# Two-sided SBUF pool placement, and the feed-forward block run in two hidden-dimension halves

A Trainium2 kernel in Tile, reviewed for correctness before it was run.

## The reference

~~~python
import jax, jax.numpy as jnp
from jax import lax
import numpy as np
D_MODEL = 2048
BATCH = 1
SEQ = 256
DEPTH = 1
MEM_TOKENS = 256
HEAD_DIM = 64
N_Q_HEADS = 16
N_KV_HEADS = 4
Q_PER_KV = N_Q_HEADS // N_KV_HEADS
ATTN_WIDTH = N_Q_HEADS * HEAD_DIM
KV_WIDTH = N_KV_HEADS * HEAD_DIM
WINDOW = 128
BLOCK = 128
ROPE_THETA = 10000.0
CONV_WIDTH = 1024
CONV_K = 3
X_HEADS = 4
X_HEAD_DIM = 128
X_WIDTH = X_HEADS * X_HEAD_DIM
FFN_HIDDEN = -(-(8 * D_MODEL) // (3 * 256)) * 256
EPS = 1e-6
IN_SIZES = (ATTN_WIDTH, KV_WIDTH, KV_WIDTH, CONV_WIDTH, CONV_WIDTH, CONV_WIDTH, D_MODEL, D_MODEL)
IN_WIDTH = ATTN_WIDTH + 2 * KV_WIDTH + 3 * CONV_WIDTH + 2 * D_MODEL
kernel_name = "hybrid_gated_swa_shortconv_xattn_block"
def rms_norm(x, g):
    xf = x.astype(jnp.float32)
    y = xf * lax.rsqrt(jnp.mean(xf * xf, axis=-1, keepdims=True) + EPS)
    return (y * g.astype(jnp.float32)).astype(x.dtype)
def rope(x, positions):
    half = HEAD_DIM // 2
    inv_freq = ROPE_THETA ** (-jnp.arange(half, dtype=jnp.float32) / half)
    ang = positions.astype(jnp.float32)[:, None] * inv_freq[None, :]
    cos = jnp.cos(ang)[None, :, None, :]
    sin = jnp.sin(ang)[None, :, None, :]
    xf = x.astype(jnp.float32)
    x1, x2 = xf[..., :half], xf[..., half:]
    out = jnp.concatenate([x1 * cos - x2 * sin, x2 * cos + x1 * sin], axis=-1)
    return out.astype(x.dtype)
def _with_prev_block(t):
    pad = [(0, 0)] * t.ndim
    pad[1] = (1, 0)
    prev = jnp.pad(t, pad)[:, :-1]
    return jnp.concatenate([prev, t], axis=2)
def sliding_window_attention(q, k, v, sinks):
    b, t = q.shape[0], q.shape[1]
    nb = t // BLOCK
    qb = q.reshape(b, nb, BLOCK, N_KV_HEADS, Q_PER_KV, HEAD_DIM)
    kband = _with_prev_block(k.reshape(b, nb, BLOCK, N_KV_HEADS, HEAD_DIM))
    vband = _with_prev_block(v.reshape(b, nb, BLOCK, N_KV_HEADS, HEAD_DIM))
    scale = HEAD_DIM ** -0.5
    s = jnp.einsum('bnqhgd,bnkhd->bnhgqk', qb, kband).astype(jnp.float32) * scale
    blk = jnp.arange(nb)[:, None]
    q_pos = blk * BLOCK + jnp.arange(BLOCK)[None, :]
    k_pos = (blk - 1) * BLOCK + jnp.arange(2 * BLOCK)[None, :]
    diff = q_pos[:, :, None] - k_pos[:, None, :]
    valid = (diff >= 0) & (diff < WINDOW) & (k_pos[:, None, :] >= 0)
    s = jnp.where(valid[None, :, None, None, :, :], s, -jnp.inf)
    sink = sinks.astype(jnp.float32).reshape(N_KV_HEADS, Q_PER_KV)[None, None, :, :, None, None]
    m = jnp.maximum(jnp.max(s, axis=-1, keepdims=True), sink)
    p = jnp.exp(s - m)
    p = p / (jnp.sum(p, axis=-1, keepdims=True) + jnp.exp(sink - m))
    o = jnp.einsum('bnhgqk,bnkhd->bnqhgd', p.astype(v.dtype), vband)
    return o.reshape(b, t, ATTN_WIDTH)
def short_gated_conv(z, gate_b, gate_c, conv_w):
    t = z.shape[1]
    cz = gate_c * z
    zp = jnp.pad(cz, ((0, 0), (CONV_K - 1, 0), (0, 0)))
    y = conv_w[0] * zp[:, 0:t]
    for j in range(1, CONV_K):
        y = y + conv_w[j] * zp[:, j:j + t]
    return gate_b * y
def cross_attention(u, mem_n, w_xq, w_xkv, w_xo):
    b, t = u.shape[0], u.shape[1]
    q = (u @ w_xq).reshape(b, t, X_HEADS, X_HEAD_DIM)
    kv = mem_n @ w_xkv
    k = kv[..., :X_WIDTH].reshape(b, -1, X_HEADS, X_HEAD_DIM)
    v = kv[..., X_WIDTH:].reshape(b, -1, X_HEADS, X_HEAD_DIM)
    s = jnp.einsum('bthd,bmhd->bhtm', q, k).astype(jnp.float32) * (X_HEAD_DIM ** -0.5)
    p = jax.nn.softmax(s, axis=-1)
    o = jnp.einsum('bhtm,bmhd->bthd', p.astype(v.dtype), v).reshape(b, t, X_WIDTH)
    return o @ w_xo
def setup_inputs(seed: int = 0) -> dict:
    key = jax.random.key(seed)
    ks = jax.random.split(key, 20)
    f32 = jnp.float32
    def w(k, shape, fan_in):
        return jax.random.normal(k, shape, f32) * (fan_in ** -0.5)
    def gain(k, shape):
        return 1.0 + 0.01 * jax.random.normal(k, shape, f32)
    return {
        "x": jax.random.normal(ks[0], (BATCH, SEQ, D_MODEL), f32),
        "mem": jax.random.normal(ks[1], (BATCH, MEM_TOKENS, D_MODEL), f32),
        "g_mix": gain(ks[2], (DEPTH, D_MODEL)),
        "w_in": w(ks[3], (DEPTH, D_MODEL, IN_WIDTH), D_MODEL),
        "conv_w": w(ks[4], (DEPTH, CONV_K, CONV_WIDTH), CONV_K),
        "attn_sinks": 0.5 * jax.random.normal(ks[5], (DEPTH, N_Q_HEADS), f32),
        "w_attn_proj": w(ks[6], (DEPTH, ATTN_WIDTH, D_MODEL), ATTN_WIDTH),
        "w_conv_proj": w(ks[7], (DEPTH, CONV_WIDTH, D_MODEL), CONV_WIDTH),
        "w_mix_out": w(ks[8], (DEPTH, D_MODEL, D_MODEL), D_MODEL),
        "g_xattn": gain(ks[9], (DEPTH, D_MODEL)),
        "g_mem": gain(ks[10], (DEPTH, D_MODEL)),
        "w_xq": w(ks[11], (DEPTH, D_MODEL, X_WIDTH), D_MODEL),
        "w_xkv": w(ks[12], (DEPTH, D_MODEL, 2 * X_WIDTH), D_MODEL),
        "w_xo": w(ks[13], (DEPTH, X_WIDTH, D_MODEL), X_WIDTH),
        "g_ffn": gain(ks[14], (DEPTH, D_MODEL)),
        "w_ffn_in": w(ks[15], (DEPTH, D_MODEL, 2 * FFN_HIDDEN), D_MODEL),
        "w_ffn_out": w(ks[16], (DEPTH, FFN_HIDDEN, D_MODEL), FFN_HIDDEN),
        "g_final": gain(ks[17], (D_MODEL,)),
    }
def reference(x, mem, g_mix, w_in, conv_w, attn_sinks, w_attn_proj, w_conv_proj, w_mix_out,
              g_xattn, g_mem, w_xq, w_xkv, w_xo, g_ffn, w_ffn_in, w_ffn_out, g_final):
    b, t = x.shape[0], x.shape[1]
    positions = jnp.arange(t, dtype=jnp.int32)
    split_points = np.cumsum(IN_SIZES)[:-1].tolist()
    h = x
    for l in range(DEPTH):
        u = rms_norm(h, g_mix[l])
        proj = u @ w_in[l]
        q, k, v, z, gb, gc, gate_a, gate_c = jnp.split(proj, split_points, axis=-1)
        q = rope(q.reshape(b, t, N_Q_HEADS, HEAD_DIM), positions)
        k = rope(k.reshape(b, t, N_KV_HEADS, HEAD_DIM), positions)
        v = v.reshape(b, t, N_KV_HEADS, HEAD_DIM)
        y_attn = sliding_window_attention(q, k, v, attn_sinks[l]) @ w_attn_proj[l]
        y_conv = short_gated_conv(z, gb, gc, conv_w[l]) @ w_conv_proj[l]
        merged = jax.nn.sigmoid(gate_a) * y_attn + jax.nn.sigmoid(gate_c) * y_conv
        h = h + merged @ w_mix_out[l]
        u = rms_norm(h, g_xattn[l])
        mem_n = rms_norm(mem, g_mem[l])
        h = h + cross_attention(u, mem_n, w_xq[l], w_xkv[l], w_xo[l])
        u = rms_norm(h, g_ffn[l])
        hid = u @ w_ffn_in[l]
        h = h + (jax.nn.silu(hid[..., :FFN_HIDDEN]) * hid[..., FFN_HIDDEN:]) @ w_ffn_out[l]
    return rms_norm(h, g_final)
_drawn_inputs = setup_inputs
def setup_inputs(seed=0):
    import zlib
    import numpy as np
    out = dict(_drawn_inputs(seed))
    spreads = {}
    factors = {'g_mix': 5.835,
     'attn_sinks': 200.0,
     'g_xattn': 64.0,
     'g_mem': 64.0,
     'g_ffn': 200.0,
     'g_final': 179.84}
    for name, (base, spread) in spreads.items():
        noise = np.random.default_rng([zlib.crc32(name.encode()), seed]).standard_normal(out[name].shape)
        drawn = base * np.exp(spread * noise) if base else spread * noise
        out[name] = __import__('jax').numpy.asarray(drawn.astype(out[name].dtype))
    for name, factor in factors.items():
        out[name] = (out[name] * factor).astype(out[name].dtype)
    return out
~~~

## The kernel before

This version passed the check below.

~~~python
from contextlib import ExitStack, nullcontext
import numpy as np
import concourse.bass as bass
import concourse.tile as tile
from concourse import mybir
from concourse.masks import make_identity
from concourse._compat import with_exitstack
F32 = mybir.dt.float32
F32R = mybir.dt.float32r
AF = mybir.ActivationFunctionType
ALU = mybir.AluOpType
AX = mybir.AxisListType
PSUM = bass.MemoryType.PSUM
P = 128
D = 2048
T = 256
NT = T // P
KD = D // P
HD = 64
NH = 16
NKV = 4
AW = NH * HD
KVW = NKV * HD
CW = 1024
KC = CW // P
XH = 4
XHD = 128
XW = XH * XHD
FF = 5632
KF = FF // P
EPS = 1e-6
C = 512
NK = 2
NEG = -3.0e38
@with_exitstack
def hybrid_block(ctx, tc, a, out):
    nc = tc.nc
    const = ctx.enter_context(tc.tile_pool(name="const", bufs=1))
    xp = ctx.enter_context(tc.tile_pool(name="xp", bufs=1))
    wp = ctx.enter_context(tc.tile_pool(name="wp", bufs=2))
    sp = ctx.enter_context(tc.tile_pool(name="sp", bufs=3))
    tiny = ctx.enter_context(tc.tile_pool(name="tiny", bufs=4))
    acc = ctx.enter_context(tc.tile_pool(name="acc", bufs=5, space=PSUM))
    tps = ctx.enter_context(tc.tile_pool(name="tps", bufs=3, space=PSUM))
    def split(hi, lo, src):
        nc.scalar.copy(hi, src)
        nc.vector.tensor_tensor(out=lo, in0=src, in1=hi.bitcast(F32), op=ALU.subtract)
    def rows_kp(W):
        v = W.rearrange("(k p) n -> p k n", p=P)
        return lambda k0, n: v[:, k0:k0 + n, :]
    def rows_pk(W, m):
        v = W.rearrange("(c p k) n -> c p k n", p=P, k=m)
        return lambda k0, n: v[k0 // m][:, k0 % m:k0 % m + n, :]
    pending = []
    def weights(W, kt, c0, cols, hooks, lead=0):
        tiles = list(range(lead)) + list(range(lead, kt, NK))
        for i, k0 in enumerate(tiles):
            for f in (hooks or {}).get(k0, ()):
                f()
            if i:
                for _ in range(-(-len(pending) // min(len(tiles) - i, C // P))):
                    next(pending.pop(0), None)
            n = 1 if k0 < lead else min(NK, kt - k0)
            raw = wp.tile([P, NK, C], F32, tag="raw", name="raw", bufs=5)
            nc.sync.dma_start(raw[:, :n, :cols], W(k0, n)[:, :, c0:c0 + cols])
            hi = wp.tile([P, NK, C], F32R, tag="whi", name="whi", bufs=3)
            lo = wp.tile([P, NK, C], F32R, tag="wlo", name="wlo", bufs=3)
            split(hi[:, :n, :cols], lo[:, :n, :cols], raw[:, :n, :cols])
            yield k0, n, hi, lo
    def gemm_ft(W, kt, X, c0, evac, cols=C, hooks=None):
        nm = cols // P
        ps = [acc.tile([P, C], F32, tag="acc", name="acc") for _ in range(nm)]
        for k0, n, hi, lo in weights(W, kt, c0, cols, hooks):
            for m in range(nm):
                ms = slice(m * P, (m + 1) * P)
                for k in range(n):
                    kk = k0 + k
                    nc.tensor.matmul(
                        ps[m], lhsT=hi[:, k, ms], rhs=X[:, kk].rearrange("p s t -> p (s t)"),
                        start=(kk == 0), stop=False,
                    )
                    nc.tensor.matmul(
                        ps[m][:, :T], lhsT=lo[:, k, ms], rhs=X[:, kk, 0, :],
                        start=False, stop=(kk == kt - 1),
                    )
        steps = []
        for m in range(nm):
            t2 = sp.tile([P, T], F32, tag="half", name="half")
            nc.scalar.copy(t2, ps[m][:, T:])
            steps.append(evac(m, ps[m][:, :T], t2))
            next(steps[-1])
        pending.extend(steps)
    def gemm_tf(W, kt, X, c0, evac, cols=C, hooks=None, last=1, lead=0, head=1):
        ps = [acc.tile([P, C], F32, tag="acc", name="acc") for _ in range(NT)]
        def part(t, k0, n, hi, lo):
            tsl = slice(t * P, (t + 1) * P)
            o = ps[t][:, :cols]
            for k in range(n):
                kk = k0 + k
                xh, xl = X[:, kk, 0, tsl], X[:, kk, 1, tsl]
                nc.tensor.matmul(o, lhsT=xh, rhs=hi[:, k, :cols], start=(kk == 0), stop=False)
                nc.tensor.matmul(o, lhsT=xh, rhs=lo[:, k, :cols], start=False, stop=False)
                nc.tensor.matmul(o, lhsT=xl, rhs=hi[:, k, :cols], start=False, stop=(kk == kt - 1))
        held = []
        for i, wt in enumerate(weights(W, kt, c0, cols, hooks, lead)):
            held.append(wt)
            if i + 1 < head or kt - NK * last < wt[0] + wt[1] < kt:
                continue
            end = held[-1][0] + held[-1][1] == kt
            with tc.manual_schedule(engines={mybir.EngineType.PE}) if end and last > 1 else nullcontext():
                for t in range(NT):
                    for w in held:
                        part(t, *w)
                    if end:
                        evac(t, ps[t][:, :cols])
            held = []
    def add(out_, p0, p1):
        nc.vector.tensor_tensor(out=out_, in0=p0, in1=p1, op=ALU.add)
    ident = const.tile([P, P], F32, name="ident")
    make_identity(nc, ident)
    warm = const.tile([P, 1], F32, name="warm")
    nc.gpsimd.memset(warm, 0.0)
    nc.scalar.activation(warm, warm, AF.Square)
    mhalf = const.tile([P, NT], F32, name="mhalf")
    nc.gpsimd.memset(mhalf, -0.5)
    ones = const.tile([P, P], F32, name="ones")
    nc.gpsimd.memset(ones, 1.0)
    def gain(n, m):
        o = const.tile([P, KD], F32, name=n)
        if m == KD:
            nc.sync.dma_start(o, a[n][0].rearrange("(p k) -> p k", k=m))
        else:
            nc.sync.dma_start(o.rearrange("p (c k) -> p c k", k=m), a[n][0].rearrange("(c p k) -> p c k", p=P, k=m))
        return o
    g_mix = gain("g_mix", KD)
    heat = tps.tile([P, C], F32, tag="tp", name="heat")
    for i in range(20):
        nc.tensor.matmul(heat[:, :P], lhsT=ident, rhs=ident, start=True, stop=True)
    mask = const.tile([P, 2, P], F32, name="mask")
    nc.gpsimd.memset(mask, 0.0)
    nc.gpsimd.affine_select(
        out=mask[:, 1, :], in_=mask[:, 1, :], compare_op=ALU.is_ge, fill=NEG,
        base=0, pattern=[[-1, P]], channel_multiplier=1,
    )
    nc.gpsimd.affine_select(
        out=mask[:, 0, :], in_=mask[:, 0, :], compare_op=ALU.is_gt, fill=NEG,
        base=0, pattern=[[1, P]], channel_multiplier=-1,
    )
    def sumsq(src, ss):
        junk = sp.tile([P, C], F32, tag="junk", name="junk", bufs=1)
        nc.scalar.activation(junk, src, AF.Square, accum_out=ss)
    def rstd_sum(ss):
        s1 = tiny.tile([P, NT], F32, tag="s1sum", name="s1sum")
        nc.vector.tensor_reduce(s1, ss, axis=AX.X, op=ALU.add)
        return rstd_from(s1)
    def rstd_from(ss):
        n = ss.shape[1]
        ms = tiny.tile([P, n], F32, tag=f"ms{n}", name="ms")
        nc.vector.tensor_scalar(ms, ss, 1.0 / D, EPS, op0=ALU.mult, op1=ALU.add)
        r = tiny.tile([P, n], F32, tag=f"rstd{n}", name="rstd")
        nc.gpsimd.tensor_tensor(out=r, in0=ms, in1=mhalf[:, :n], op=ALU.pow)
        return r
    Q = 32
    NJ = T // Q
    sel = const.tile([P, Q], F32, name="sel")
    nc.gpsimd.tensor_tensor(out=sel, in0=ident[:, 0:Q], in1=ident[:, Q:2 * Q], op=ALU.add)
    for i in (2, 3):
        nc.gpsimd.tensor_tensor(out=sel, in0=sel, in1=ident[:, i * Q:(i + 1) * Q], op=ALU.add)
    def feat(stage, m, k0, n, kx, g, X, j0=0, nj=NJ):
        nt = nj * Q
        xt = sp.tile([P, n, nt], F32, tag="xt", name="xt", bufs=2)
        v = stage.rearrange("p j (a k) -> p k j a", k=m)
        for k in range(n):
            nc.vector.transpose(xt[:, k, :].rearrange("p (j b) -> p j b", b=Q), v[:, k0 + k, j0:j0 + nj, :])
        high_low([xt[:, k, :] for k in range(n)], kx, g, X, slice(j0 * Q, j0 * Q + nt))
    def high_low(srcs, kx, g, X, tsl=slice(0, T)):
        for k, src in enumerate(srcs):
            gk = g[:, kx + k:kx + k + 1]
            xh, xl = X[:, kx + k, 0, tsl], X[:, kx + k, 1, tsl]
            nc.scalar.activation(xh, src, AF.Copy, scale=gk)
            nc.vector.scalar_tensor_tensor(
                out=xl, in0=src, scalar=gk, in1=xh.bitcast(F32), op0=ALU.mult, op1=ALU.subtract)
    def stage_in(stage, src, i, j0=0, nj=NJ, eng=nc.sync):
        v = src.rearrange("(j b) (i f) -> i b j f", b=Q, i=P // Q)
        eng.dma_start(stage[Q * i:Q * (i + 1), j0:j0 + nj, :], v[i][:, j0:j0 + nj, :])
    def stage_rms(stage, name):
        ss = tiny.tile([P, NJ], F32, tag="ssj", name="ssj")
        for j in range(NJ):
            sumsq(stage[:, j, :], ss[:, j:j + 1])
        z = sp.tile([P, NJ, Q], F32, tag="rw", name="z", bufs=2)
        nc.vector.tensor_tensor(
            out=z, in0=ss.unsqueeze(2).broadcast_to([P, NJ, Q]), in1=sel.unsqueeze(1).broadcast_to([P, NJ, Q]),
            op=ALU.mult)
        ps = tps.tile([P, T], F32, tag="tp", name="ssp")
        nc.tensor.matmul(ps, lhsT=ones, rhs=z.rearrange("p j b -> p (j b)"), start=True, stop=True)
        w = sp.tile([P, NT, P], F32, tag="rw", name="w", bufs=2)
        nc.vector.tensor_tensor(
            out=w, in0=ps.rearrange("p (t n) -> p t n", n=P), in1=ident.unsqueeze(1).broadcast_to([P, NT, P]),
            op=ALU.mult)
        s1 = tiny.tile([P, NT], F32, tag="s1sum", name="s1sum")
        nc.vector.tensor_reduce(s1, w, axis=AX.X, op=ALU.add)
        r = rstd_from(s1)
        return r, spread(r, name)
    def bounce(c, st, eng=nc.sync):
        hd = dp.tile([T, C], F32, tag="hd", name="hd")
        eng.dma_start(hd.rearrange("(t p) f -> p t f", p=P), h[:, :, c * C:(c + 1) * C])
        for i in range(P // Q):
            stage_in(st, hd, i, eng=eng)
    def spread(r, name):
        rB = const.tile([P, T], F32, tag="rB", name=name, bufs=2)
        tp = tps.tile([P, T], F32, tag="tp", name="tp")
        for t in range(NT):
            w = sp.tile([P, P], F32, tag="rw", name="rw", bufs=2)
            nc.vector.tensor_scalar(w, ones, r[:, t:t + 1], None, op0=ALU.mult)
            nc.tensor.transpose(tp[:, t * P:(t + 1) * P], w, ident)
        nc.vector.tensor_copy(rB, tp)
        return rB
    def scale(o, rB):
        nc.vector.tensor_tensor(out=o, in0=o, in1=rB, op=ALU.mult)
    with ExitStack() as ph:
        mp = ph.enter_context(tc.tile_pool(name="mp", bufs=1))
        ap_ = ph.enter_context(tc.tile_pool(name="ap", bufs=2))
        W = rows_pk(a["w_in"][0], KD)
        x0 = mp.tile([P, NJ, C], F32, tag="x0", name="x0")
        X1 = xp.tile([P, KD, 2, T], F32R, tag="X", name="X1")
        HJ = NJ // 2
        def x_in(th):
            for i in range(P // Q):
                stage_in(x0, a["x"][0], i, th * HJ, HJ)
        def x_feat(k0, th):
            feat(x0, KD, k0, 2, k0, g_mix, X1, th * HJ, HJ)
        first = {k: [lambda k=k: feat(x0, KD, k, 2, k, g_mix, X1)] for k in range(4, KD, 2)}
        first[0] = [lambda: x_in(0), lambda: x_feat(0, 0), lambda: x_feat(2, 0)]
        first[1] = [lambda: x_in(1), lambda: x_feat(0, 1), lambda: x_feat(2, 1)]
        q_sb = mp.tile([P, NT, AW], F32, tag="sc", name="q_sb")
        k_sb = mp.tile([P, NT, KVW], F32, tag="k_sb", name="k_sb")
        v_sb = mp.tile([P, NT, KVW], F32, tag="v_sb", name="v_sb")
        def evac_q(c):
            def evac(t, p):
                if not r0:
                    r0.extend(stage_rms(x0, "r0B"))
                nc.scalar.activation(q_sb[:, t, c * C:(c + 1) * C], p, AF.Copy, scale=r0[0][:, t:t + 1])
            return evac
        r0 = []
        gemm_tf(W, KD, X1, 0, evac_q(0), hooks=first, lead=4, head=2)
        NR = 3 * KC
        rows = const.tile([NR, P], F32, name="rows")
        nc.sync.dma_start(rows, a["conv_w"][0].rearrange("j (r c) -> (j r) c", c=P))
        cols_ps = tps.tile([P, C], F32, tag="tp", name="cols_ps")
        nc.tensor.transpose(cols_ps[:, :NR], rows, ident[:NR, :NR])
        colv = const.tile([P, NR], F32, name="colv")
        nc.vector.tensor_copy(colv, cols_ps[:, :NR])
        rope = const.tile([P, NT, 2, HD // 2], F32, name="rope")
        nc.sync.dma_start(rope, a["rope_table"].rearrange("(t p) s d -> p t s d", p=P))
        sink = const.tile([P, NH], F32, name="sink")
        nc.sync.dma_start(sink, a["attn_sinks"].broadcast_to([P, NH]))
        g_x, g_mem, g_ffn = gain("g_xattn", C // P), gain("g_mem", KD), gain("g_ffn", C // P)
        gemm_tf(W, KD, X1, C, evac_q(1))
        def evac_kv(t, p):
            nc.scalar.activation(k_sb[:, t, :], p[:, :KVW], AF.Copy, scale=r0[0][:, t:t + 1])
            nc.scalar.activation(v_sb[:, t, :], p[:, KVW:], AF.Copy, scale=r0[0][:, t:t + 1])
        gemm_tf(W, KD, X1, AW, evac_kv)
        sa = mp.tile([P, KD, T], F32, tag="sa", name="sa")
        def rotary(s_sb, nh):
            for t in range(NT):
              for h0 in range(0, nh, 8):
                n8 = min(8, nh - h0)
                v = s_sb[:, t, h0 * HD:(h0 + n8) * HD].rearrange("p (h s d) -> p h s d", s=2, d=HD // 2)
                x1, x2 = v[:, :, 0, :], v[:, :, 1, :]
                cs = rope[:, t:t + 1, 0, :].broadcast_to([P, n8, HD // 2])
                sn = rope[:, t:t + 1, 1, :].broadcast_to([P, n8, HD // 2])
                tm = [sa[:, i, :].rearrange("p (h d) -> p h d", d=HD // 2)[:, :n8, :] for i in range(4)]
                tt = nc.gpsimd.tensor_tensor
                tt(out=tm[0], in0=x1, in1=cs, op=ALU.mult)
                tt(out=tm[1], in0=x2, in1=sn, op=ALU.mult)
                tt(out=tm[2], in0=x2, in1=cs, op=ALU.mult)
                tt(out=tm[3], in0=x1, in1=sn, op=ALU.mult)
                tt(out=x1, in0=tm[0], in1=tm[1], op=ALU.subtract)
                tt(out=x2, in0=tm[2], in1=tm[3], op=ALU.add)
        rotary(k_sb, NKV)
        rotary(q_sb, NH)
        yc = mp.tile([P, KC, 2, T], F32R, tag="yc", name="yc")
        for c in range(CW // C):
            zts = []
            def evac_z(m, p0, p1, zts=zts):
                if not zts:
                    zts.append(mp.tile([P, C // P, T], F32, tag="zt", name="zt"))
                zt = zts[0]
                add(zt[:, m, :], p0, p1)
                yield
                scale(zt[:, m, :], r0[1])
                scale(zt[:, m, :], r0[1])
            gemm_ft(W, KD, X1, AW + 2 * KVW + c * C, evac_z)
            def evac_c(m, p0, p1, c=c, zts=zts):
                zt = zts[0]
                cz = mp.tile([P, T + 2], F32, tag="cz", name="cz", bufs=4)
                nc.vector.memset(cz[:, 0:2], 0.0)
                add(cz[:, 2:], p0, p1)
                yield
                nc.vector.tensor_tensor(out=cz[:, 2:], in0=cz[:, 2:], in1=zt[:, m, :], op=ALU.mult)
                mm = c * (C // P) + m
                w = [colv[:, j * KC + mm:j * KC + mm + 1] for j in range(3)]
                y = zt[:, m, :]
                nc.vector.tensor_scalar(y, cz[:, 0:T], w[0], None, op0=ALU.mult)
                for j in (1, 2):
                    nc.vector.scalar_tensor_tensor(
                        out=y, in0=cz[:, j:j + T], scalar=w[j], in1=y, op0=ALU.mult, op1=ALU.add)
            gemm_ft(W, KD, X1, AW + 2 * KVW + 2 * CW + c * C, evac_c)
            def evac_b(m, p0, p1, c=c, zts=zts):
                zt = zts[0]
                mm = c * (C // P) + m
                s = sp.tile([P, T], F32, tag="s1", name="s1", bufs=4)
                add(s, p0, p1)
                yield
                scale(s, r0[1])
                nc.vector.tensor_tensor(out=s, in0=s, in1=zt[:, m, :], op=ALU.mult)
                split(yc[:, mm, 0, :], yc[:, mm, 1, :], s)
            gemm_ft(W, KD, X1, AW + 2 * KVW + CW + c * C, evac_b)
        qT = mp.tile([P, NH // 2, T], F32, tag="qT", name="qT")
        kT = mp.tile([P, 2, NKV // 2, T], F32, tag="kT", name="kT")
        ks_sb = mp.tile([P, NT, KVW], F32, tag="ks_sb", name="ks_sb")
        oT = mp.tile([P, AW // P, 2, T], F32R, tag="x0", name="oT")
        def qk_T():
            kv = k_sb.rearrange("p t (a b d) -> p t a b d", b=2, d=HD)
            kw = ks_sb.rearrange("p t (a b d) -> p t a b d", b=2, d=HD)
            for b in range(2):
                nc.gpsimd.tensor_copy(kw[:, :, :, b, :], kv[:, :, :, 1 - b, :])
            for sw, src in enumerate((k_sb, ks_sb)):
                tp = tps.tile([P, 2, T], F32, tag="tp", name="tp")
                for i in range(2):
                    for t in range(NT):
                        nc.tensor.transpose(tp[:, i, t * P:(t + 1) * P], src[:, t, i * P:(i + 1) * P], ident)
                nc.vector.tensor_copy(kT[:, sw], tp)
            for i in range(0, NH // 2, 2):
                tp = tps.tile([P, 2, T], F32, tag="tp", name="tp")
                for j in range(2):
                    for t in range(NT):
                        nc.tensor.transpose(
                            tp[:, j, t * P:(t + 1) * P], q_sb[:, t, (i + j) * P:(i + j + 1) * P], ident)
                nc.vector.tensor_copy(qT[:, i:i + 2, :], tp)
        pr = {}
        def scores(g):
            kv = g
            p_sb = ap_.tile([P, 4, 3, P], F32, tag="p_sb", name="p_sb")
            mx = tiny.tile([P, 2, 4], F32, tag="mx", name="mx")
            for t in range(NT):
                nk = t + 1
                sps = [tps.tile([P, 2, nk, P], F32, tag="tp", name="sps") for _ in range(2)]
                for j in range(2):
                    for par in range(2):
                        b = 64 * par
                        sw = 0 if par == kv % 2 else 1
                        hh = 4 * kv + 2 * j + par
                        nc.tensor.matmul(
                            sps[par][:, j].rearrange("p a b -> p (a b)"),
                            lhsT=qT[b:b + 64, hh // 2, t * P:(t + 1) * P],
                            rhs=kT[b:b + 64, sw, kv // 2, 0:nk * P],
                            start=True, stop=True,
                        )
                for par in range(2):
                    for j in range(2):
                        nc.vector.scalar_tensor_tensor(
                            out=p_sb[:, 2 * j + par, t:2 * t + 1, :], in0=sps[par][:, j], scalar=HD ** -0.5,
                            in1=mask[:, 2 - nk:2, :], op0=ALU.mult, op1=ALU.add)
                nc.vector.tensor_reduce(
                    mx[:, t, :], p_sb[:, :, t:2 * t + 1, :].rearrange("p j a b -> p j (a b)"),
                    axis=AX.X, op=ALU.max)
            skb = sink[:, 4 * kv:4 * kv + 4].unsqueeze(1).broadcast_to([P, 2, 4])
            nm = tiny.tile([P, 2, 4], F32, tag="nm", name="nm")
            nc.vector.tensor_tensor(out=mx, in0=mx, in1=skb, op=ALU.max)
            nc.vector.tensor_scalar(nm, mx, -1.0, None, op0=ALU.mult)
            es = tiny.tile([P, 2, 4], F32, tag="es", name="es")
            nc.vector.tensor_tensor(out=es, in0=skb, in1=mx, op=ALU.subtract)
            nc.scalar.activation(es, es, AF.Exp)
            sm = tiny.tile([P, 2, 4], F32, tag="sm", name="sm")
            for t in range(NT):
                for j in range(4):
                    blk = p_sb[:, j, t:2 * t + 1, :]
                    nc.scalar.activation(blk, blk, AF.Exp, bias=nm[:, t, j:j + 1], accum_out=sm[:, t, j:j + 1])
            nc.vector.tensor_tensor(out=sm, in0=sm, in1=es, op=ALU.add)
            nc.vector.reciprocal(sm, sm)
            for t in range(NT):
                for j in range(4):
                    blk = p_sb[:, j, t:2 * t + 1, :]
                    nc.vector.tensor_scalar(blk, blk, sm[:, t, j:j + 1], None, op0=ALU.mult)
            pr[g] = p_sb
        pT = {}
        def probs_T(g):
            p_sb = pr.pop(g)
            pt = ap_.tile([P, 3, 4, P], F32, tag="pt", name="pt", bufs=1)
            for b in range(3):
                tp = tps.tile([P, 4, P], F32, tag="tp", name="tp")
                for j in range(4):
                    nc.tensor.transpose(tp[:, j, :], p_sb[:, j, b, :], ident)
                nc.scalar.copy(pt[:, b], tp)
            pT[g] = pt
        def values(g):
            pt = pT.pop(g)
            vs = slice(g * HD, (g + 1) * HD)
            for t in range(NT):
                ops = tps.tile([P, 2, P], F32, tag="tp", name="ops")
                for par in range(2):
                    for kb in range(t + 1):
                        nc.tensor.matmul(
                            ops[64 * par:64 * par + 64],
                            lhsT=v_sb[:, kb, vs], rhs=pt[:, t + kb, par::2, :],
                            start=(kb == 0), stop=(kb == t),
                        )
                sl = slice(t * P, (t + 1) * P)
                split(oT[:, 2 * g:2 * g + 2, 0, sl], oT[:, 2 * g:2 * g + 2, 1, sl], ops)
        sc = mp.tile([P, KD, T], F32, tag="sc", name="sc")
        steps = {
            0: [qk_T], 1: [lambda: scores(0)], 2: [lambda: probs_T(0), lambda: scores(1)],
            3: [lambda: values(0), lambda: probs_T(1), lambda: scores(2)],
            4: [lambda: values(1), lambda: probs_T(2), lambda: scores(3)],
            5: [lambda: values(2), lambda: probs_T(3)], 6: [lambda: values(3)],
        }
        i = 0
        for dst, base in ((sa, AW + 2 * KVW + 3 * CW), (sc, AW + 2 * KVW + 3 * CW + D)):
            for c in range(D // C):
                hooks = {4 * j + 2: [f] for j, f in enumerate(steps.get(i, ()))}
                i += 1
                def evac_g(m, p0, p1, c=c, dst=dst):
                    o = dst[:, c * (C // P) + m, :]
                    add(o, p0, p1)
                    yield
                    scale(o, r0[1])
                    nc.scalar.activation(o, o, AF.Sigmoid)
                gemm_ft(W, KD, X1, base + c * C, evac_g, hooks=hooks)
        MG = xp.tile([P, KD, 2, T], F32R, tag="X", name="MG")
        for c in range(D // C):
            def evac_a(m, p0, p1, c=c):
                mm = c * (C // P) + m
                s = sp.tile([P, T], F32, tag="s1", name="s1", bufs=4)
                add(s, p0, p1)
                yield
                nc.vector.tensor_tensor(out=sa[:, mm, :], in0=s, in1=sa[:, mm, :], op=ALU.mult)
            def evac_m(m, p0, p1, c=c):
                mm = c * (C // P) + m
                s = sp.tile([P, T], F32, tag="s1", name="s1", bufs=4)
                add(s, p0, p1)
                yield
                nc.vector.tensor_tensor(out=s, in0=s, in1=sc[:, mm, :], op=ALU.mult)
                nc.vector.tensor_tensor(out=s, in0=s, in1=sa[:, mm, :], op=ALU.add)
                split(MG[:, mm, 0, :], MG[:, mm, 1, :], s)
            gemm_ft(rows_kp(a["w_attn_proj"][0]), AW // P, oT, c * C, evac_a)
            gemm_ft(rows_kp(a["w_conv_proj"][0]), KC, yc, c * C, evac_m)
        while pending:
            next(pending.pop(0), None)
    def residual(c, ss, r=None):
        def evac(t, p):
            o = h[:, t, c * C:(c + 1) * C]
            if r is None:
                nc.vector.tensor_tensor(out=o, in0=p, in1=o, op=ALU.add)
            else:
                nc.vector.scalar_tensor_tensor(
                    out=o, in0=p, scalar=r[:, t:t + 1], in1=o, op0=ALU.mult, op1=ALU.add)
            sumsq(o, ss[:, t, c:c + 1])
        return evac
    hp = ctx.enter_context(tc.tile_pool(name="hp", bufs=1))
    dp = ctx.enter_context(tc.tile_pool(name="dp", bufs=2, space=bass.MemoryType.DRAM))
    h = hp.tile([P, NT, D], F32, name="h")
    with ExitStack() as ph:
        cp = ph.enter_context(tc.tile_pool(name="cp", bufs=1))
        cap = ph.enter_context(tc.tile_pool(name="cap", bufs=2))
        mem = cp.tile([P, NJ, C], F32, tag="mem", name="mem")
        xv = a["x"][0].rearrange("(t p) d -> p t d", p=P)
        XM = cp.tile([P, KD, 2, T], F32R, tag="XM", name="XM")
        X2 = xp.tile([P, KD, 2, T], F32R, tag="X", name="X2")
        ss1 = tiny.tile([P, NT, D // C], F32, tag="ssc", name="ss1")
        rm, hs = [], {}
        def h_stage(c):
            hs[c] = cp.tile([P, NJ, P], F32, tag="hst", name="hst", bufs=4)
            bounce(c, hs[c])
        def h_feat(c, k, g, X):
            feat(hs[c], C // P, k, 2, c * (C // P) + k, g, X)
        def mem_feat(k):
            feat(mem, KD, k, 2, k, g_mem, XM)
        for c in range(D // C):
            hooks = {4: [lambda: nc.gpsimd.dma_start(h[:, :, c * C:(c + 1) * C], xv[:, :, c * C:(c + 1) * C])]}
            if c < 2:
                hooks[8] = [lambda: stage_in(mem, a["mem"][0], 2 * c, eng=nc.gpsimd)]
                hooks[12] = [lambda: stage_in(mem, a["mem"][0], 2 * c + 1, eng=nc.gpsimd)]
            else:
                for i in range(4):
                    hooks[2 + 4 * i] = [lambda i=i: mem_feat((c - 2) * KD // 2 + 2 * i)]
            if c:
                hooks[4].append(lambda: h_stage(c - 1))
            if c == D // C - 1:
                hooks[4].append(lambda: rm.extend(stage_rms(mem, "rmB")))
            gemm_tf(rows_kp(a["w_mix_out"][0]), KD, MG, c * C, residual(c, ss1), hooks=hooks)
        xkT = cp.tile([P, XH, T], F32, tag="xkT", name="xkT")
        xs = cp.tile([P, NJ * C], F32, tag="mem", name="xs")
        xqT = xs[:, :XH * T].rearrange("p (h t) -> p h t", h=XH)
        xvs = xs[:, XH * T:XH * T + NT * XW].rearrange("p (t f) -> p t f", t=NT)
        xp_sb = xs[:, XH * T + NT * XW:XH * T + NT * XW + XH * NT * T].rearrange("p (h t m) -> p h t m", h=XH, t=NT)
        def evac_xk(m, p0, p1):
            add(xkT[:, m, :], p0, p1)
            yield
            scale(xkT[:, m, :], rm[1])
        hooks = {0: [lambda: h_stage(D // C - 1)]}
        for i in range(6):
            hooks[2 * i + 4] = [lambda i=i: h_feat(i // 2, i % 2 * 2, g_x, X2)]
        gemm_ft(rows_pk(a["w_xkv"][0], KD), KD, XM, 0, evac_xk, hooks=hooks)
        def evac_xq(m, p0, p1):
            add(xqT[:, m, :], p0, p1)
            yield
        HW = XW // 2
        def evac_xv(half):
            def evac(t, p):
                nc.scalar.activation(xvs[:, t, half * HW:(half + 1) * HW], p, AF.Copy, scale=rm[0][:, t:t + 1])
            return evac
        hooks = {2: [lambda: h_feat(D // C - 1, 0, g_x, X2)], 6: [lambda: h_feat(D // C - 1, 2, g_x, X2)]}
        gemm_tf(rows_pk(a["w_xkv"][0], KD), KD, XM, XW, evac_xv(0), cols=HW, hooks=hooks)
        gemm_ft(rows_pk(a["w_xq"][0], C // P), KD, X2, 0, evac_xq)
        r1 = rstd_sum(ss1)
        SC = XHD ** -0.5
        rs = tiny.tile([P, 2, NT], F32, tag="rs", name="rs")
        nc.vector.tensor_scalar(rs[:, 0, :], r1, SC, None, op0=ALU.mult)
        nc.vector.tensor_scalar(rs[:, 1, :], r1, -SC, None, op0=ALU.mult)
        mx = tiny.tile([P, XH, NT], F32, tag="xmx", name="xmx")
        sm = tiny.tile([P, XH, NT], F32, tag="xsm", name="xsm")
        pts = {}
        xo = cp.tile([P, XH, 2, T], F32R, tag="xo", name="xo")
        def xscores(hh):
            sps = tps.tile([P, NT, T], F32, tag="tp", name="sps")
            for t in range(NT):
                nc.tensor.matmul(sps[:, t], lhsT=xqT[:, hh, t * P:(t + 1) * P], rhs=xkT[:, hh, :],
                                 start=True, stop=True)
            nc.vector.tensor_reduce(mx[:, hh, :], sps, axis=AX.X, op=ALU.max)
            nc.vector.tensor_tensor(out=mx[:, hh, :], in0=mx[:, hh, :], in1=rs[:, 1, :], op=ALU.mult)
            for t in range(NT):
                nc.scalar.activation(xp_sb[:, hh, t, :], sps[:, t], AF.Exp, scale=rs[:, 0, t:t + 1],
                                     bias=mx[:, hh, t:t + 1], accum_out=sm[:, hh, t:t + 1])
            nc.vector.reciprocal(sm[:, hh, :], sm[:, hh, :])
            for t in range(NT):
                nc.vector.tensor_scalar(xp_sb[:, hh, t, :], xp_sb[:, hh, t, :], sm[:, hh, t:t + 1], None,
                                        op0=ALU.mult)
        def xprobs_T(hh):
            pt = cap.tile([P, NT, T], F32, tag="xpt", name="xpt", bufs=XH)
            tp = tps.tile([P, NT, T], F32, tag="tp", name="tp")
            for mb in range(NT):
                for t in range(NT):
                    nc.tensor.transpose(tp[:, mb, t * P:(t + 1) * P], xp_sb[:, hh, t, mb * P:(mb + 1) * P], ident)
            nc.scalar.copy(pt, tp)
            pts[hh] = pt
        def xvalues(hh):
            pt = pts[hh]
            ops = tps.tile([P, T], F32, tag="tp", name="ops")
            for mb in range(NT):
                nc.tensor.matmul(ops, lhsT=xvs[:, mb, hh * XHD:(hh + 1) * XHD], rhs=pt[:, mb, :],
                                 start=(mb == 0), stop=(mb == NT - 1))
            split(xo[:, hh, 0, :], xo[:, hh, 1, :], ops)
        hooks = {i: [lambda i=i: xscores(i // 2)] for i in range(0, 2 * XH, 2)}
        for i in range(XH):
            hooks[2 * i + 8] = [lambda i=i: xprobs_T(i)]
        hooks[12] += [lambda: xvalues(0)]
        hooks[14] += [lambda: xvalues(1)]
        gemm_tf(rows_pk(a["w_xkv"][0], KD), KD, XM, XW + HW, evac_xv(1), cols=HW, hooks=hooks)
        ss2 = tiny.tile([P, NT, D // C], F32, tag="ssc", name="ss2")
        X3 = xp.tile([P, KD, 2, T], F32R, tag="X", name="X3")
        def h_turn(c, k):
            tp = tps.tile([P, 2, T], F32, tag="tp", name="tp")
            m = C // P
            for i in range(2):
                for t in range(NT):
                    nc.tensor.transpose(
                        tp[:, i, t * P:(t + 1) * P], h[:, t, c * C + k + i:(c + 1) * C:m], ident)
            high_low([tp[:, i, :] for i in range(2)], c * m + k, g_ffn, X3)
        for c in range(D // C):
            if c:
                hooks = {0: [lambda: h_turn(c - 1, 0)], 2: [lambda: h_turn(c - 1, 2)]}
            else:
                hooks = {2: [lambda: xvalues(2), lambda: xvalues(3)]}
            gemm_tf(rows_kp(a["w_xo"][0]), XH, xo, c * C, residual(c, ss2), hooks=hooks)
    with ExitStack() as ph:
        fp = ph.enter_context(tc.tile_pool(name="fp", bufs=1))
        gT = fp.tile([P, KF, 2, T], F32R, tag="gT", name="gT")
        Wi = rows_pk(a["w_ffn_in"][0], C // P)
        r2 = []
        for c in range(FF // C):
            sts = []
            def evac_1(m, p0, p1, sts=sts):
                if not sts:
                    sts.append(fp.tile([P, C // P, T], F32, tag="st", name="st"))
                st = sts[0]
                add(st[:, m, :], p0, p1)
                yield
                if not r2:
                    r2.append(rstd_sum(ss2))
                    r2.append(spread(r2[0], "r2B"))
                scale(st[:, m, :], r2[1])
                nc.scalar.activation(st[:, m, :], st[:, m, :], AF.Silu)
            def evac_2(m, p0, p1, c=c, sts=sts):
                st = sts[0]
                mm = c * (C // P) + m
                s = sp.tile([P, T], F32, tag="s1", name="s1", bufs=4)
                add(s, p0, p1)
                yield
                nc.vector.tensor_tensor(out=s, in0=s, in1=st[:, m, :], op=ALU.mult)
                split(gT[:, mm, 0, :], gT[:, mm, 1, :], s)
            hooks = {} if c else {2: [lambda: h_turn(D // C - 1, 0)], 6: [lambda: h_turn(D // C - 1, 2)]}
            gemm_ft(Wi, KD, X3, c * C, evac_1, hooks=hooks)
            gemm_ft(Wi, KD, X3, FF + c * C, evac_2)
        ss3 = [tiny.tile([P, D // C], F32, tag=f"ss3{t}", name="ss3") for t in range(NT)]
        late = xp.tile([P, D + NT * C], F32, tag="X", name="late")
        gf = late[:, :D]
        og = [late[:, D + t * C:D + (t + 1) * C] for t in range(NT)]
        ov = out[0].rearrange("(t p) d -> p t d", p=P)
        def last_residual(c):
            def evac(t, p):
                o = h[:, t, c * C:(c + 1) * C]
                nc.vector.scalar_tensor_tensor(
                    out=o, in0=p, scalar=r2[0][:, t:t + 1], in1=o, op0=ALU.mult, op1=ALU.add)
                sumsq(o, ss3[t][:, c:c + 1])
                end = c == D // C - 1
                nc.vector.tensor_tensor(out=og[t] if end else o, in0=o, in1=gf[:, c * C:(c + 1) * C], op=ALU.mult)
                if end:
                    store(t)
            return evac
        def store(t):
            s1 = tiny.tile([P, 1], F32, tag="s13", name="s13")
            nc.vector.tensor_reduce(s1, ss3[t], axis=AX.X, op=ALU.add)
            r3 = rstd_from(s1)
            for c in range(D // C):
                o = h[:, t, c * C:(c + 1) * C]
                src = og[t] if c == D // C - 1 else o
                if c % 2:
                    nc.scalar.activation(o, src, AF.Copy, scale=r3)
                else:
                    nc.vector.tensor_scalar(o, src, r3, None, op0=ALU.mult)
                nc.sync.dma_start(ov[:, t, c * C:(c + 1) * C], o)
        for c in range(D // C):
            hooks = None if c else {8: [lambda: nc.sync.dma_start(
                gf, a["g_final"].unsqueeze(0).broadcast_to([P, D]))]}
            gemm_tf(rows_kp(a["w_ffn_out"][0]), KF, gT, c * C, last_residual(c), hooks=hooks, last=3 if c == D // C - 1 else 1)
def _rope_table():
    half = HD // 2
    inv = np.float32(10000.0) ** (-np.arange(half, dtype=np.float32) / np.float32(half))
    ang = np.arange(T, dtype=np.float32)[:, None] * inv.astype(np.float32)[None, :]
    return np.stack([np.cos(ang), np.sin(ang)], axis=1).astype(np.float32)
_INS = ["x", "mem", "g_mix", "w_in", "conv_w", "attn_sinks", "w_attn_proj", "w_conv_proj", "w_mix_out",
        "g_xattn", "g_mem", "w_xq", "w_xkv", "w_xo", "g_ffn", "w_ffn_in", "w_ffn_out", "g_final"]
def kernel(**inputs):
    import concourse.bacc as bacc
    from concourse.bass_utils import run_bass_kernel_spmd
    nc = bacc.Bacc("TRN2", target_bir_lowering=False, num_devices=1)
    arrays, aps = {}, {}
    host = {n: np.ascontiguousarray(inputs[n]) for n in _INS}
    host["rope_table"] = _rope_table()
    for n, v in host.items():
        arrays[f"in_{n}"] = v
        aps[n] = nc.dram_tensor(f"in_{n}", v.shape, mybir.dt.from_np(v.dtype), kind="ExternalInput").ap()
    out = nc.dram_tensor("out_0", (1, T, D), F32, kind="ExternalOutput").ap()
    with tile.TileContext(nc, schedule_with_timeline_sim=True) as tc:
        hybrid_block(tc, aps, out)
    r = run_bass_kernel_spmd(nc, [arrays], core_ids=[0])
    return r.results[0]["out_0"]
~~~

## The change

The change places tiles that matmuls read over a long span (oT, yc, XM, xo, gT), and x0, whose slot oT takes, in pools on the left of SBUF. Staging, scratch and elementwise tiles go in pools with `side="right"`, so that a phase's new tiles land on memory freed early by the phase before. The feed-forward block is cut into six and five chunks of 512 hidden columns. Each part fills a smaller `gT`, multiplies it by the matching rows of `w_ffn_out`, and adds the result, scaled by `r2`, into `h`. The freed space lets `gf` and `og` have their own tiles, while X3 stays resident for the second part.

~~~diff
--- before.py
+++ after.py
@@ -37,10 +37,11 @@
     nc = tc.nc
     const = ctx.enter_context(tc.tile_pool(name="const", bufs=1))
     xp = ctx.enter_context(tc.tile_pool(name="xp", bufs=1))
     wp = ctx.enter_context(tc.tile_pool(name="wp", bufs=2))
-    sp = ctx.enter_context(tc.tile_pool(name="sp", bufs=3))
-    tiny = ctx.enter_context(tc.tile_pool(name="tiny", bufs=4))
+    rp = ctx.enter_context(tc.tile_pool(name="rp", bufs=2, side="right"))
+    sp = ctx.enter_context(tc.tile_pool(name="sp", bufs=3, side="right"))
+    tiny = ctx.enter_context(tc.tile_pool(name="tiny", bufs=4, side="right"))
     acc = ctx.enter_context(tc.tile_pool(name="acc", bufs=5, space=PSUM))
     tps = ctx.enter_context(tc.tile_pool(name="tps", bufs=3, space=PSUM))
     def split(hi, lo, src):
         nc.scalar.copy(hi, src)
@@ -60,9 +61,9 @@
             if i:
                 for _ in range(-(-len(pending) // min(len(tiles) - i, C // P))):
                     next(pending.pop(0), None)
             n = 1 if k0 < lead else min(NK, kt - k0)
-            raw = wp.tile([P, NK, C], F32, tag="raw", name="raw", bufs=5)
+            raw = rp.tile([P, NK, C], F32, tag="raw", name="raw", bufs=5)
             nc.sync.dma_start(raw[:, :n, :cols], W(k0, n)[:, :, c0:c0 + cols])
             hi = wp.tile([P, NK, C], F32R, tag="whi", name="whi", bufs=3)
             lo = wp.tile([P, NK, C], F32R, tag="wlo", name="wlo", bufs=3)
             split(hi[:, :n, :cols], lo[:, :n, :cols], raw[:, :n, :cols])
@@ -217,12 +218,13 @@
         return rB
     def scale(o, rB):
         nc.vector.tensor_tensor(out=o, in0=o, in1=rB, op=ALU.mult)
     with ExitStack() as ph:
-        mp = ph.enter_context(tc.tile_pool(name="mp", bufs=1))
-        ap_ = ph.enter_context(tc.tile_pool(name="ap", bufs=2))
+        mo = ph.enter_context(tc.tile_pool(name="mo", bufs=1))
+        mp = ph.enter_context(tc.tile_pool(name="mp", bufs=1, side="right"))
+        ap_ = ph.enter_context(tc.tile_pool(name="ap", bufs=2, side="right"))
         W = rows_pk(a["w_in"][0], KD)
-        x0 = mp.tile([P, NJ, C], F32, tag="x0", name="x0")
+        x0 = mo.tile([P, NJ, C], F32, tag="x0", name="x0")
         X1 = xp.tile([P, KD, 2, T], F32R, tag="X", name="X1")
         HJ = NJ // 2
         def x_in(th):
             for i in range(P // Q):
@@ -278,9 +280,9 @@
                 tt(out=x1, in0=tm[0], in1=tm[1], op=ALU.subtract)
                 tt(out=x2, in0=tm[2], in1=tm[3], op=ALU.add)
         rotary(k_sb, NKV)
         rotary(q_sb, NH)
-        yc = mp.tile([P, KC, 2, T], F32R, tag="yc", name="yc")
+        yc = mo.tile([P, KC, 2, T], F32R, tag="yc", name="yc")
         for c in range(CW // C):
             zts = []
             def evac_z(m, p0, p1, zts=zts):
                 if not zts:
@@ -318,9 +320,9 @@
             gemm_ft(W, KD, X1, AW + 2 * KVW + CW + c * C, evac_b)
         qT = mp.tile([P, NH // 2, T], F32, tag="qT", name="qT")
         kT = mp.tile([P, 2, NKV // 2, T], F32, tag="kT", name="kT")
         ks_sb = mp.tile([P, NT, KVW], F32, tag="ks_sb", name="ks_sb")
-        oT = mp.tile([P, AW // P, 2, T], F32R, tag="x0", name="oT")
+        oT = mo.tile([P, AW // P, 2, T], F32R, tag="x0", name="oT")
         def qk_T():
             kv = k_sb.rearrange("p t (a b d) -> p t a b d", b=2, d=HD)
             kw = ks_sb.rearrange("p t (a b d) -> p t a b d", b=2, d=HD)
             for b in range(2):
@@ -456,17 +458,18 @@
                 nc.vector.scalar_tensor_tensor(
                     out=o, in0=p, scalar=r[:, t:t + 1], in1=o, op0=ALU.mult, op1=ALU.add)
             sumsq(o, ss[:, t, c:c + 1])
         return evac
-    hp = ctx.enter_context(tc.tile_pool(name="hp", bufs=1))
+    hp = ctx.enter_context(tc.tile_pool(name="hp", bufs=1, side="right"))
     dp = ctx.enter_context(tc.tile_pool(name="dp", bufs=2, space=bass.MemoryType.DRAM))
     h = hp.tile([P, NT, D], F32, name="h")
     with ExitStack() as ph:
-        cp = ph.enter_context(tc.tile_pool(name="cp", bufs=1))
-        cap = ph.enter_context(tc.tile_pool(name="cap", bufs=2))
+        co = ph.enter_context(tc.tile_pool(name="co", bufs=1))
+        cp = ph.enter_context(tc.tile_pool(name="cp", bufs=1, side="right"))
+        cap = ph.enter_context(tc.tile_pool(name="cap", bufs=2, side="right"))
         mem = cp.tile([P, NJ, C], F32, tag="mem", name="mem")
         xv = a["x"][0].rearrange("(t p) d -> p t d", p=P)
-        XM = cp.tile([P, KD, 2, T], F32R, tag="XM", name="XM")
+        XM = co.tile([P, KD, 2, T], F32R, tag="XM", name="XM")
         X2 = xp.tile([P, KD, 2, T], F32R, tag="X", name="X2")
         ss1 = tiny.tile([P, NT, D // C], F32, tag="ssc", name="ss1")
         rm, hs = [], {}
         def h_stage(c):
@@ -520,9 +523,9 @@
         nc.vector.tensor_scalar(rs[:, 1, :], r1, -SC, None, op0=ALU.mult)
         mx = tiny.tile([P, XH, NT], F32, tag="xmx", name="xmx")
         sm = tiny.tile([P, XH, NT], F32, tag="xsm", name="xsm")
         pts = {}
-        xo = cp.tile([P, XH, 2, T], F32R, tag="xo", name="xo")
+        xo = co.tile([P, XH, 2, T], F32R, tag="xo", name="xo")
         def xscores(hh):
             sps = tps.tile([P, NT, T], F32, tag="tp", name="sps")
             for t in range(NT):
                 nc.tensor.matmul(sps[:, t], lhsT=xqT[:, hh, t * P:(t + 1) * P], rhs=xkT[:, hh, :],
@@ -573,41 +576,24 @@
             else:
                 hooks = {2: [lambda: xvalues(2), lambda: xvalues(3)]}
             gemm_tf(rows_kp(a["w_xo"][0]), XH, xo, c * C, residual(c, ss2), hooks=hooks)
     with ExitStack() as ph:
-        fp = ph.enter_context(tc.tile_pool(name="fp", bufs=1))
-        gT = fp.tile([P, KF, 2, T], F32R, tag="gT", name="gT")
+        fo = ph.enter_context(tc.tile_pool(name="fo", bufs=1))
+        fp = ph.enter_context(tc.tile_pool(name="fp", bufs=1, side="right"))
         Wi = rows_pk(a["w_ffn_in"][0], C // P)
         r2 = []
-        for c in range(FF // C):
-            sts = []
-            def evac_1(m, p0, p1, sts=sts):
-                if not sts:
-                    sts.append(fp.tile([P, C // P, T], F32, tag="st", name="st"))
-                st = sts[0]
-                add(st[:, m, :], p0, p1)
-                yield
-                if not r2:
-                    r2.append(rstd_sum(ss2))
-                    r2.append(spread(r2[0], "r2B"))
-                scale(st[:, m, :], r2[1])
-                nc.scalar.activation(st[:, m, :], st[:, m, :], AF.Silu)
-            def evac_2(m, p0, p1, c=c, sts=sts):
-                st = sts[0]
-                mm = c * (C // P) + m
-                s = sp.tile([P, T], F32, tag="s1", name="s1", bufs=4)
-                add(s, p0, p1)
-                yield
-                nc.vector.tensor_tensor(out=s, in0=s, in1=st[:, m, :], op=ALU.mult)
-                split(gT[:, mm, 0, :], gT[:, mm, 1, :], s)
-            hooks = {} if c else {2: [lambda: h_turn(D // C - 1, 0)], 6: [lambda: h_turn(D // C - 1, 2)]}
-            gemm_ft(Wi, KD, X3, c * C, evac_1, hooks=hooks)
-            gemm_ft(Wi, KD, X3, FF + c * C, evac_2)
         ss3 = [tiny.tile([P, D // C], F32, tag=f"ss3{t}", name="ss3") for t in range(NT)]
-        late = xp.tile([P, D + NT * C], F32, tag="X", name="late")
-        gf = late[:, :D]
-        og = [late[:, D + t * C:D + (t + 1) * C] for t in range(NT)]
+        gf = fp.tile([P, D], F32, name="gf")
+        og = [fp.tile([P, C], F32, name=f"og{t}") for t in range(NT)]
         ov = out[0].rearrange("(t p) d -> p t d", p=P)
+        NC4 = C // P
+        bounds = [0, (FF // C + 1) // 2, FF // C]
+        def partial(c):
+            def evac(t, p):
+                o = h[:, t, c * C:(c + 1) * C]
+                nc.vector.scalar_tensor_tensor(
+                    out=o, in0=p, scalar=r2[0][:, t:t + 1], in1=o, op0=ALU.mult, op1=ALU.add)
+            return evac
         def last_residual(c):
             def evac(t, p):
                 o = h[:, t, c * C:(c + 1) * C]
                 nc.vector.scalar_tensor_tensor(
@@ -629,12 +615,42 @@
                     nc.scalar.activation(o, src, AF.Copy, scale=r3)
                 else:
                     nc.vector.tensor_scalar(o, src, r3, None, op0=ALU.mult)
                 nc.sync.dma_start(ov[:, t, c * C:(c + 1) * C], o)
-        for c in range(D // C):
-            hooks = None if c else {8: [lambda: nc.sync.dma_start(
-                gf, a["g_final"].unsqueeze(0).broadcast_to([P, D]))]}
-            gemm_tf(rows_kp(a["w_ffn_out"][0]), KF, gT, c * C, last_residual(c), hooks=hooks, last=3 if c == D // C - 1 else 1)
+        for part, (b0, b1) in enumerate(zip(bounds, bounds[1:])):
+            kg = (b1 - b0) * NC4
+            gT = fo.tile([P, bounds[1] * NC4, 2, T], F32R, tag="gT", name="gT")
+            for c in range(b0, b1):
+                sts = []
+                def evac_1(m, p0, p1, sts=sts):
+                    if not sts:
+                        sts.append(fp.tile([P, NC4, T], F32, tag="st", name="st"))
+                    st = sts[0]
+                    add(st[:, m, :], p0, p1)
+                    yield
+                    if not r2:
+                        r2.append(rstd_sum(ss2))
+                        r2.append(spread(r2[0], "r2B"))
+                    scale(st[:, m, :], r2[1])
+                    nc.scalar.activation(st[:, m, :], st[:, m, :], AF.Silu)
+                def evac_2(m, p0, p1, mm=(c - b0) * NC4, sts=sts, gT=gT):
+                    st = sts[0]
+                    s = sp.tile([P, T], F32, tag="s1", name="s1", bufs=4)
+                    add(s, p0, p1)
+                    yield
+                    nc.vector.tensor_tensor(out=s, in0=s, in1=st[:, m, :], op=ALU.mult)
+                    split(gT[:, mm + m, 0, :], gT[:, mm + m, 1, :], s)
+                hooks = {} if c else {2: [lambda: h_turn(D // C - 1, 0)], 6: [lambda: h_turn(D // C - 1, 2)]}
+                gemm_ft(Wi, KD, X3, c * C, evac_1, hooks=hooks)
+                gemm_ft(Wi, KD, X3, FF + c * C, evac_2)
+            Wo = rows_kp(a["w_ffn_out"][0][b0 * C:b1 * C, :])
+            for c in range(D // C):
+                if not part:
+                    gemm_tf(Wo, kg, gT, c * C, partial(c))
+                    continue
+                hooks = None if c else {8: [lambda: nc.sync.dma_start(
+                    gf, a["g_final"].unsqueeze(0).broadcast_to([P, D]))]}
+                gemm_tf(Wo, kg, gT, c * C, last_residual(c), hooks=hooks, last=3 if c == D // C - 1 else 1)
 def _rope_table():
     half = HD // 2
     inv = np.float32(10000.0) ** (-np.arange(half, dtype=np.float32) / np.float32(half))
     ang = np.arange(T, dtype=np.float32)[:, None] * inv.astype(np.float32)[None, :]
~~~

## The check

The check is the build for the chip, then a run in the instruction-level simulator with its race detector on. The run must end, and the outputs must be finite and agree with the reference within bounds. The ways it can end:

A. it passes
B. a data race: two accesses to the same memory (SBUF, PSUM or DRAM) that nothing orders, a PSUM bank conflict among them
C. a semaphore race: a wait that different increments can meet, or an increment or clear that is not ordered with a wait and can change what the wait sees
D. deadlock or hang: instructions wait on each other for ever, whether the build finds the cycle, the simulator stops, or the run times out
E. NaN or inf turns up in an output or on the way
F. wrong values: finite, but they differ from the reference by more than the check allows
G. a read of memory that was never written or still holds another tile's data, or an access out of bounds
H. the build refuses the kernel: no space, an operand or instruction that the hardware rules do not allow, or a check of the builder such as low-precision accumulation
I. the chip stops the program with an error

## The review, before the run

**Reuse of gT (one slot, two tiles).** `gT = fo.tile([P, bounds[1] * NC4, 2, T], ...)` is traced twice under one tag with `bufs=1`. Part 1 first writes it in the second half of `evac_2` for c=6. By then all four `partial(c)` gemms, the last readers of the first tile, are already traced. The slot wait therefore points backwards and there is no cycle. The generators bind `gT=gT` and `mm=(c - b0) * NC4` as defaults, so a delayed step cannot write into the wrong half.

**Delayed steps against readers.** After c=5, four `evac_2` tails sit in `pending`. The first partial gemm has kg=24, which gives 12 weight trips. The drain rate is ceil(4/4)=1 per trip, so the tails run at trips 1 to 4. Chunks 20 to 23 are first read at trips 10 and 11. In part 1, kg=20 gives 10 trips; the tails again finish by trip 4, and chunks 16 to 19 are read at trips 8 and 9. Every gT read follows its write in program order. Part 1 writes 20 of 24 chunks and reads exactly 20.

**Indices.** `bounds` is [0, 6, 11]. `w_ffn_out` rows b0*512 to b1*512, split as (k p), give k = (c-b0)*4+m, which matches `gT[:, mm + m]`. The row counts are 3072 = 24·128 and 2560 = 20·128.

**Last gemm.** With `last=3` and kt=20, the trips ending at 16 and 18 are held and the one ending at 20 releases them. Three weight tiles are held against `bufs=3`, as before. `start` and `stop` still follow kk==0 and kk==kt-1. The hook at k0=8 exists in a 20-chunk loop, so `gf` is loaded before its first use in `last_residual(0)`.

**h.** `h_turn(D // C - 1, ...)` runs only for c=0, before any `partial` changes `h`. X3 is not rewritten afterwards; the old `late` tile, which took its slot, is gone. `partial` and `last_residual` update the same slices of `h`, and Tile orders them. The sum of squares is taken only after the second addition.

**Small tiles.** `st` has one slot. Its last reader, the `evac_2` tail, is drained before the next `evac_1` writes it, including across the part boundary. `s1` holds four outstanding tiles in four slots. `rstd2` is taken four times in all against four slots, so no take waits for a slot that `r2[0]` holds. `og0` and `og1` have distinct names, as the `gain` tiles do, so they do not share a slot.

**SBUF space, bytes per partition.** Phase 1 on the left is about 5728+32768+24576+32768 = 95840. On the right it is 20480+15360+2176+59520+18432 = 115968. The sum, 211808, equals the old layout and is below 212992, the usable size the Trainium skill's SBUF page implies (224 less 16 KiB). Slack is only about 1.2 KB, but nothing was added to this phase. Phase 3 falls to roughly 182 KB.

**Overlap across sides.** In phase 2 `co` ends near 104032, while phase 1's right side began near 97024. So `xo` lies over old `ap_` tiles. Those were last read by PE transposes and value matmuls in the gate phase. `xo` is written from the PSUM result of later PE matmuls, so this is ordered even apart from Tile's release tracking. In phase 3 `fo` ends near 112224, below phase 2's right edge near 113536.

**Pool nesting.** Each side closes last-in first-out: ap_ and mp, then cap and cp, then fp, with hp below the last two.

**PSUM.** `acc` (5 banks) and `tps` (3 banks) are unchanged. Partial gemms take two `acc` tiles in program order.

**Numerics.** silu(r·a)·b is scaled by r at each addition. Splitting the sum in two only adds one fp32 rounding.

**Least trust.** The two-sided placement deserves it, being tight in phase 1 and dependent on releases between pools of opposite sides. No failing path was found.

A 84%, B 3%, C 1%, D 4%, E 1%, F 2%, G 2%, H 3%, I 0%.

Forecast: A.

## The result

The version passed the check. It also gave the right result on a Trainium2 chip.

## Which parts matter

Each of these was run through the same check:

- the change without its part at lines 464 to 524 (from `cp = ph.enter_context(tc.tile_pool(name="cp", bufs=1))`) of the kernel before: passed the check

## Why

The check passed with the whole change, and again without the phase-two pool moves at lines 464 to 524 of the kernel before. The reasons below are read from the code.

**One slot, two gT tiles.** `fo` has `bufs=1`, and `gT = fo.tile([P, bounds[1] * NC4, 2, T], ...)` is traced once per part. The first tile's last readers are the four `gemm_tf(Wo, kg, gT, c * C, partial(c))` calls of part 0. The second tile's first write is the `split` in the `evac_2` tail of chunk 6, which stands later in code order. The waiter follows the holder, so the wait can be met. Tracing part 1's `Wi` gemms ahead of part 0's partial gemms would put the waiter first and invite a deadlock (not run).

**Delayed tails.** Four `evac_2` tails are in `pending` when the first partial gemm starts. That gemm has kg = 24, hence 12 trips, and drains one tail on each of trips 1 to 4. The chunks those tails write, 20 to 23, are read at trips 10 and 11. In part 1, kg = 20 gives 10 trips and the reads come at trips 8 and 9.

The default `mm=(c - b0) * NC4` carries weight. A tail runs after `c` has moved on, because the next chunk, or the partial loop that also uses the name `c`, has begun. Reading `c` in the tail would write the wrong chunk (not run). The default `gT=gT` is only a precaution, since all tails of a part run before the next tile is traced.

**Chunk counts.** Part 1 writes 20 of 24 chunks. `kg = (b1 - b0) * NC4` limits the gemm to those 20, and `a["w_ffn_out"][0][b0 * C:b1 * C, :]` gives exactly 20 row blocks of 128. Using `bounds[1] * NC4` as kt would read four unwritten chunks and run off the weight view (not run).

**Addition into h.** `partial` and `last_residual` both add into the same slice of `h` with the factor `r2[0]`. The sum over the hidden dimension is linear, so two scaled additions equal one apart from fp32 rounding. Of these two, only `last_residual` holds `sumsq` and the product with `gf`, so both come after the second addition. The product in `partial` would have scaled an unfinished sum, and a `sumsq` taken there instead would have measured one (not run).

**X3.** Part 1 reads X3 after part 0's output gemms. `gf` and `og` now come from `fp`, so no other tile takes the `X` slot again.

**Held weights.** In the last gemm, kt = 20 and `last=3` hold the trips that end at 16 and 18 until 20. That is three `whi` and three `wlo` tiles in three slots. With `last=4` the fourth `split` would wait for a slot whose readers stand later in the code, and some of those readers follow reads of the fourth tile on PE: a cycle (not run).

**Space and overlap.** Phase one needs 95840 bytes on the left and 115968 on the right, 211808 in all, under about 212992. In phase three `fo` ends near 112224, below the lower edge of phase two's right side near 113536. It lies over the old `co` area, whose tiles were last read by matmuls traced before any gT write.

**Not settled.** No tool output shows the addresses, so these edges are computed from tile sizes. The run without the phase-two moves shows that `co` and the right-hand `cp` and `cap` are not needed for a correct result. The other pool moves and the two-part loop were not left out separately. Nothing shown measures speed.

## On a chip

A simulator pass alone does not show what depends on the chip's real timing; the Trainium skill's VectorE page, for one, reports stale values on silicon for a same-engine read after a write with no semaphore. Here the stated result says that the version also gave the right values on a Trainium2 chip. Nothing shown says how often it was run there.

## The review in hindsight

The forecast of A was right. The deciding step was to set the drain of `pending` against the trips that read the last chunks: "the tails run at trips 1 to 4. Chunks 20 to 23 are first read at trips 10 and 11." Together with the trace order of the two gT tiles, that closed the main new hazards.

The place named as least trusted was the two-sided placement. The run without the phase-two part of it also passed. By the tile sizes, a left-hand `cp` there runs from 63072 to about 140896 and still covers the old `ap_` area, so that run does not test a layout free of such an overlap.

The count given for `r2[0]` holds: four tiles of tag `rstd2` fit four slots, and no later tile of that tag is taken. One figure is loose: phase three adds up to 183008 bytes, 112224 left and 70784 right, slightly above the figure given, which does not affect the conclusion.

## What to carry to other kernels

When a loop is cut into parts that reuse a single-slot tile, check in trace order that every reader of the first tile stands before the first write of the second. Count the trips at which deferred steps run against the trips that read their output, and check that every loop variable a deferred step uses is bound when the step is made. For a partial second half, check that the read count equals the written count and not the tile's full size. When pools move to the other side of memory, add up both sides for each phase, and find which old tiles the new ones cover and what last read them.
